# A change to a kernel

A Trainium2 kernel in Tile. Each change is traced through the code before it is run; then its result is given, and at the end why.

## The inputs

From the reference program:

~~~python
D_MODEL = 1024
BATCH = 1
SEQ = 256
DEPTH = 2
CHUNK = 64
N_META = 16
META_PAD = CHUNK - N_META
HEAD_DIM = 64
A_HEADS = 8
IDX_HEADS = 8
IDX_DIM = 64
DSA_MAX_K = 256
A_QBLK = 64
B_HEADS = 8
B_VDIM = 2 * HEAD_DIM
C_HEADS = 8
C_KV_HEADS = 2
C_WINDOW = 128
C_WIN_CHUNKS = C_WINDOW // CHUNK
D_WIDTH = 512
POOL_WINDOWS = (2, 4, 8, 16)
D_GROUP = D_WIDTH // len(POOL_WINDOWS)
D_FF = 2816
EPS = 1e-6
NEG = -1e30
EVEN_SIZES = ([A_HEADS * HEAD_DIM] * 3 + [IDX_HEADS * IDX_DIM, IDX_DIM, IDX_HEADS]
              + [B_HEADS * HEAD_DIM] * 2 + [B_HEADS * B_VDIM] * 2)
EVEN_IN = sum(EVEN_SIZES)
EVEN_OUT = A_HEADS * HEAD_DIM + B_HEADS * B_VDIM
ODD_SIZES = [C_HEADS * HEAD_DIM, C_KV_HEADS * HEAD_DIM, C_KV_HEADS * HEAD_DIM, D_WIDTH]
ODD_IN = sum(ODD_SIZES)
ODD_OUT = C_HEADS * HEAD_DIM + D_WIDTH
N_EVEN = (DEPTH + 1) // 2
N_ODD = DEPTH // 2
kernel_name = "hybrid_streaming_dsa_retention_swa_pool"
_drawn_inputs = setup_inputs
def setup_inputs(seed: int = 0) -> dict:
    key = jax.random.key(seed)
    ks = jax.random.split(key, 21)
    f32 = jnp.float32
    nrm = lambda k, shape, fan: jax.random.normal(k, shape, f32) * fan ** -0.5
    gain = lambda k, shape: 1.0 + 0.05 * jax.random.normal(k, shape, f32)
    return {
        "x": jax.random.normal(ks[0], (BATCH, SEQ, D_MODEL), f32),
        "meta_tokens": jax.random.normal(ks[1], (N_META, D_MODEL), f32),
        "ffn1_norm": gain(ks[2], (DEPTH, D_MODEL)),
        "ffn1_w_in": nrm(ks[3], (DEPTH, D_MODEL, 2 * D_FF), D_MODEL),
        "ffn1_w_out": nrm(ks[4], (DEPTH, D_FF, D_MODEL), D_FF),
        "mix_norm": gain(ks[5], (DEPTH, D_MODEL)),
        "ffn2_norm": gain(ks[6], (DEPTH, D_MODEL)),
        "ffn2_w_in": nrm(ks[7], (DEPTH, D_MODEL, 2 * D_FF), D_MODEL),
        "ffn2_w_out": nrm(ks[8], (DEPTH, D_FF, D_MODEL), D_FF),
        "ev_w_in": nrm(ks[9], (N_EVEN, D_MODEL, EVEN_IN), D_MODEL),
        "ev_a_q_norm": gain(ks[10], (N_EVEN, HEAD_DIM)),
        "ev_a_k_norm": gain(ks[11], (N_EVEN, HEAD_DIM)),
        "ev_w_out": nrm(ks[12], (N_EVEN, EVEN_OUT, D_MODEL), EVEN_OUT),
        "od_w_in": nrm(ks[13], (N_ODD, D_MODEL, ODD_IN), D_MODEL),
        "od_c_q_norm": gain(ks[14], (N_ODD, HEAD_DIM)),
        "od_c_k_norm": gain(ks[15], (N_ODD, HEAD_DIM)),
        "od_c_sinks": 0.5 * jax.random.normal(ks[16], (N_ODD, C_HEADS), f32),
        "od_d_mix": nrm(ks[17], (N_ODD, len(POOL_WINDOWS), D_GROUP, D_GROUP), D_GROUP),
        "od_d_scale": gain(ks[18], (N_ODD, D_WIDTH)),
        "od_w_out": nrm(ks[19], (N_ODD, ODD_OUT, D_MODEL), ODD_OUT),
    }
def setup_inputs(seed=0):
    import zlib
    import numpy as np
    out = dict(_drawn_inputs(seed))
    spreads = {}
    factors = {'ev_a_q_norm': 8.0,
     'ev_a_k_norm': 8.0,
     'od_c_q_norm': 8.0,
     'od_c_k_norm': 8.0,
     'od_c_sinks': 8.0,
     'od_d_scale': 3.092}
    for name, (base, spread) in spreads.items():
        noise = np.random.default_rng([zlib.crc32(name.encode()), seed]).standard_normal(out[name].shape)
        drawn = base * np.exp(spread * noise) if base else spread * noise
        out[name] = __import__('jax').numpy.asarray(drawn.astype(out[name].dtype))
    for name, factor in factors.items():
        out[name] = (out[name] * factor).astype(out[name].dtype)
    return out
~~~

## The kernel

This version passes the check below. Parts that the changes do not touch are left out, as marked.

~~~python
import math
from contextlib import ExitStack
import numpy as np
import concourse.bass as bass
import concourse.tile as tile
from concourse import mybir
from concourse._compat import with_exitstack
from concourse.hw_specs import get_activation_tables
F32 = mybir.dt.float32
F32R = mybir.dt.float32r
AF = mybir.ActivationFunctionType
OP = mybir.AluOpType
AX = mybir.AxisListType
D = 1024
T = 272
META = 16
SEQ = 256
KD = D // 128
FF = 2816
KF = FF // 128
# ... lines 21 to 23 left out
GONE = -3e38
# ... lines 25 to 27 left out
KEYS = ((0, 72), (72, 72), (144, 128))
RKEYS = ((0, 128), (128, 72), (200, 72))
NKEYS = (144, T)
QOFF = (0, 144)
# ... lines 32 to 49 left out
OD_GROUPS = ([("ck", 0), ("cq", 0), ("cv", 0), ("cq", 1), ("cq", 2), ("cq", 3)] + [("dx", i) for i in (3, 2, 1, 0)])
# ... lines 51 to 64 left out
UNIT = 8
# ... lines 66 to 76 left out
CALM = 2500
class Plan:
    FULL, HALF = "full", "half"
    def __init__(self):
        self.free = dict(PE=0.0, DVE=0.0, ACT=0.0, POOL=0.0, SP=0.0)
        self.at = {}
        self.born, self.used, self.last = {}, {}, {}
# ... lines 84 to 106 left out
        self.free[eng] = t + busy
# ... lines 108 to 113 left out
    def tile(self, name, tag, bufs):
        q = self.last.setdefault(tag, [])
        if len(q) >= bufs:
            self.born[name] = self.used.get(q.pop(0), 0.0)
        q.append(name)
    def note(self, eng, op, a, k):
# ... lines 120 to 122 left out
        if "dma" in op:
            out, src = (a[0], a[1]) if len(a) > 1 else (k["out"], k["in_"])
# ... lines 125 to 184 left out
    def tile(self, shape, dt, tag=None, name=None, bufs=1):
        t = self.real.tile(shape, dt, tag=tag, name=name, bufs=bufs) if tag else self.real.tile(shape, dt, name=name)
        if tag:
            self.plan.tile(t.name, tag, bufs)
        return t
class Engines:
    def __init__(self, nc, plan):
        self.nc = nc
        self.tensor, self.vector, self.scalar, self.gpsimd, self.sync = (
            Engine(e, plan, n) for e, n in ((nc.tensor, "PE"), (nc.vector, "DVE"), (nc.scalar, "ACT"),
# ... lines 195 to 197 left out
class Weights:
    RAW, RING, MORE, AHEAD = 3, 6, 4, 4
    def __init__(self, nc, pool, w, plan):
# ... lines 201 to 203 left out
        self.first = [sum(self.sizes[:i]) for i in range(len(self.sizes))]
        self.chunk_of = [c for c, n in enumerate(self.sizes) for _ in range(n)]
        self.raw, self.src, self.parts = {}, {}, {}
        self.halves, self.pool2, self.at = False, None, 0
        self.loaded = self.split_to = self.i = 0
    def load(self, upto):
        while self.loaded < min(upto, len(self.sizes)):
            c = self.loaded
            n = self.sizes[c] * UNIT * 128
            t = self.pool.tile([128, 2 * UNIT * 128], F32, tag="raw", name="raw", bufs=self.RAW)
            ap = bass.AP(tensor=self.w.tensor, offset=self.w.offset + self.first[c] * UNIT * 128 * 128,
# ... lines 215 to 218 left out
    def load_part(self, eng, i, n):
        c, o = divmod(i * 128, 2 * UNIT * 128)
        if o == 0:
            self.raw[c] = self.pool.tile([128, 2 * UNIT * 128], F32, tag="raw", name="raw", bufs=self.RAW)
            self.loaded = c + 1
        eng.dma_start(self.raw[c][:, o:o + n * 128], bass.AP(
            tensor=self.w.tensor, offset=self.w.offset + c * 2 * UNIT * 128 * 128 + o,
            ap=[[2 * UNIT * 128, 128], [1, n * 128]]))
    def split_first(self, i, n):
        u, o = divmod(i, UNIT)
# ... lines 229 to 231 left out
        self.pending[u] = 2 if o + n < UNIT else 1
        self.part(u, slice(o * 128, (o + n) * 128))
    def part(self, u, s):
        src, (hi, lo) = self.src[u], self.parts[u]
        self.nc.scalar.activation(hi[:, s], src[:, s], AF.Copy)
        self.lows.append((u, hi, lambda eng: eng.tensor_tensor(lo[:, s], src[:, s], hi[:, s].bitcast(F32),
                                                               op=OP.subtract)))
        if not self.wait:
            self.low()
    def low(self, upto=None):
        free = self.plan.free
        while self.lows:
            u, hi, f = self.lows[0]
# ... lines 245 to 251 stand in the diff
            self.pending[u] -= 1
            if not self.pending[u]:
                self.done_with(u)
    def lengthen(self, pool):
        self.pool2 = pool
    def open_unit(self, u):
        n = UNIT * 128
        c = self.chunk_of[u]
        self.load(c + 1)
        o = (u - self.first[c]) * n
        self.src[u] = self.raw[c][:, o:o + n]
        pool, name, bufs = self.pool, "", self.RING
# ... lines 264 to 269 left out
    def split(self, goal):
        while self.split_to < min(goal, 2 * N_UNITS):
# ... lines 272 to 276 left out
            self.pending[u] = self.pending.get(u, 2 if not half and n == 1 else 1)
            self.part(u, slice(half * UNIT * 64, (half + n) * UNIT * 64))
    def done_with(self, u):
        c = self.chunk_of[u]
        self.src.pop(u)
# ... lines 282 to 284 left out
    def next(self):
        u, j = divmod(self.i, UNIT)
        if j in (0, UNIT // 2):
# ... lines 288 to 291 left out
        hi, lo = self.parts[u]
        s = slice(j * 128, (j + 1) * 128)
        return hi[:, s], lo[:, s]
class Trunk:
    def __init__(self, tc, ctx, a, out):
        self.plan = Plan()
        self.tc, self.nc, self.a, self.out = tc, Engines(tc.nc, self.plan), a, out
        self.keep = Pool(ctx.enter_context(tc.tile_pool(name="keep", bufs=1)), self.plan)
        self.psum = ctx.enter_context(tc.tile_pool(name="psum", bufs=4, space=bass.MemoryType.PSUM))
        self.ring = Pool(ctx.enter_context(tc.tile_pool(name="ring", bufs=1)), self.plan)
        ctx.enter_context(tc.manual_schedule())
        self.w = Weights(self.nc, self.ring, a["w"], self.plan)
        self.live = self.reserve = 0
# ... lines 305 to 307 left out
    def spawn(self, gen):
        self.tasks.append([self.clock, gen, None])
    def after(self, eng, *aps):
        return lambda: self.plan.ready(eng, aps)
    def calm(self, eng, ns, *aps):
        free = self.plan.free
        return lambda: free[eng] < free["PE"] + ns and self.plan.ready(eng, aps)
    def room(self, k):
        while self.live + k + self.reserve > 8:
            yield 1
# ... lines 318 to 342 left out
    def bank(self, tag):
        self.live += 1
        return self.psum.tile([128, 512], F32, tag="bank", name=tag, bufs=8)
    def mmw(self, ps, hi, lo, start, stop, shared=False):
        mm = self.nc.nc.tensor.matmul
        wh, wl = self.w.next()
        mm(ps, wh, hi, start=start, stop=False, skip_group_check=shared)
        mm(ps, wh, lo, start=False, stop=False, skip_group_check=shared)
        mm(ps, wl, hi, start=False, stop=stop, skip_group_check=shared)
# ... lines 352 to 359 left out
        self.nc.scalar.activation(r0, mean, AF.Ln, bias=self.eps)
        self.nc.scalar.activation(r0, r0, AF.Exp, scale=-0.5)
        return r0, u
    def rsqrt(self, out, mean):
        on = self.nc.vector
        r0, u = self.rsqrt_table(mean)
        on.scalar_tensor_tensor(u, mean, EPS, r0, op0=OP.add, op1=OP.mult)
        on.scalar_tensor_tensor(u, u, -0.5, r0, op0=OP.mult, op1=OP.mult)
        on.scalar_tensor_tensor(out, u, 1.5, r0, op0=OP.add, op1=OP.mult)
    def rsqrt_steps(self, out, mean):
        on = self.nc.vector
# ... lines 371 to 373 left out
        on.scalar_tensor_tensor(u, mean, EPS, u, op0=OP.add, op1=OP.mult)
        on.scalar_tensor_tensor(out, u, -3.0, r0, op0=OP.add, op1=OP.mult)
    def copy(self, *pairs):
        free = self.plan.free
        copy = self.nc.scalar.copy if free["ACT"] < free["DVE"] else self.nc.vector.tensor_copy
        for out, src in pairs:
            copy(out, src)
    def two_parts(self, v):
        hi = self.keep.tile([128, T], F32R, tag="shi", name="shi", bufs=2)[:, :v.shape[-1]]
        self.nc.scalar.activation(hi, v, AF.Copy)
        yield self.after("DVE", hi)
        lo = self.keep.tile([128, T], F32R, tag="slo", name="slo", bufs=2)[:, :v.shape[-1]]
        self.nc.vector.tensor_tensor(lo, v, hi.bitcast(F32), op=OP.subtract)
# ... lines 387 to 396 left out
    def x_lo(self, m, norm, c):
        hi = self.xh[m]
        lo = self.keep.tile([128, T], F32R, tag="xlo", name="xlo", bufs=KD)
# ... lines 400 to 405 left out
        for _ in self.finish_steps(m, ps, coef, norm, c):
# ... lines 407 to 411 left out
        nc.vector.scalar_tensor_tensor(h, ps, coef, h, op0=OP.mult, op1=OP.add)
# ... lines 413 to 428 left out
    def finish2(self, b, ps, norm):
        nc, c, ms = self.nc, slice(META, T), (2 * b, 2 * b + 1)
        two = lambda t: t.rearrange("p (m t) -> p m t", m=2)
        h = two(self.hall[:, NPAR + 2 * b * T:NPAR + 2 * b * T + 2 * T])[:, :, c]
        yield self.after("DVE", ps)
        nc.vector.tensor_tensor(h, two(ps), h, op=OP.add)
# ... lines 435 to 477 left out
        ps = self.bank("sd")[:, :n]
# ... lines 479 to 485 left out
    def start(self):
# ... lines 487 to 496 left out
        ps = self.bank("sd")
        for _ in range(WARM):
# ... lines 499 to 508 left out
        self.ident = keep.tile([128, 128], F32, name="ident")
# ... lines 510 to 530 left out
    def ffn(self, c, next_norm, first=False):
        nc = self.nc
        self.w.halves = False
        with ExitStack() as es:
            hp = Pool(es.enter_context(self.tc.tile_pool(name="ffn", bufs=1)), self.plan)
# ... lines 536 to 540 left out
            def act(j, pg, pu):
# ... lines 542 to 552 left out
                lo = hp.tile([128, T], F32R, tag="hlo", name="hlo", bufs=KF)
# ... lines 554 to 560 left out
            for (p, j), k in (order_ffn_in0 if first else order_ffn_in)():
# ... lines 562 to 565 left out
                while k not in self.x:
                    self.tick()
                hi, lo = self.x[k]
                d = done[p, j] = done.get((p, j), 0) + 1
                self.mmw(banks[p, j], hi[:, c], lo[:, c], d == 1, d == KD)
                if p == 1 and d == KD:
                    self.spawn(act(j, banks.pop((0, j)), banks.pop((1, j))))
            self.x = {}
            for m, k in order_ffn_out():
                if k == 0:
                    ps = self.bank("mm")[:, :n]
                while k not in hid:
                    self.tick()
                hi, lo = hid[k]
                self.mmw(ps, hi[:, c], lo[:, c], k == 0, k == KF - 1)
# ... lines 581 to 583 left out
    def evac(self, ps, pool, tag, bufs, c=slice(0, T)):
        while self.r is None:
            self.tick()
        t = pool.tile([128, T], F32, tag=tag, name=tag, bufs=bufs)
        self.live -= 1
        self.nc.vector.tensor_tensor(t[:, c], ps, self.r[:, c], op=OP.mult)
        return t
    def head_norm(self, raw, gain, pool, exact, put, c=slice(0, T)):
# ... lines 592 to 594 left out
        while self.norms[1] < n - 1:
# ... lines 596 to 599 left out
        if exact:
            yield self.after("PE", sq)
            yield from self.room(1)
            ps = self.bank("sd")[:, :c.stop - c.start]
            nc.tensor.matmul(ps, self.ones[:, 2], sq, start=True, stop=True)
        else:
            yield self.after("ACT", sq)
            parts = yield from self.two_parts(sq)
            yield self.after("PE", parts[1])
            yield from self.room(1)
            ps = self.bank("sd")[:, :c.stop - c.start]
# ... lines 611 to 613 left out
        yield from self.rsqrt_steps(rr, ps)
        self.live -= 1
        yield self.after("DVE", rr)
# ... lines 617 to 619 left out
    def to_tokens(self, raw, put):
        nc = self.nc
        yield self.after("PE", raw)
        yield from self.room(1)
        ps = self.bank("sd")
        for i, (o, n) in enumerate(KEYS):
            nc.tensor.transpose(ps[:n, i * 128:(i + 1) * 128], raw[:, o:o + n], self.ident)
        yield self.after("ACT", ps)
        put(ps)
        self.live -= 1
    def main_bank(self):
# ... lines 631 to 712 stand in the diff
        self.w.halves = True
# ... lines 714 to 720 stand in the diff
            nc.gpsimd.dma_start(cau, a["causal"])
            gq8 = mp.tile([128, 1], F32, name="gq8")
            nc.vector.tensor_scalar(gq8, self.par[:, 48:49], 0.0625, None, op0=OP.mult)
            gk = mp.tile([128, 1], F32, name="gk")
            nc.vector.tensor_scalar(gk, self.par[:, 49:50], -0.5, None, op0=OP.mult)
            vA = mp.tile([128, 3, 512], F32, name="vA")
            kd = mp.tile([128, 128], F32, name="kd")
            vd = mp.tile([128, 512], F32, name="vd")
            nc.gpsimd.memset(kd, 0.0)
            nc.gpsimd.memset(vd, 0.0)
            st = dict(att=0, ret=0, used=0, vA=0, iq=0, silu=0)
            got = {n: {} for n in ("iq", "ak", "aq", "bk", "bq", "bg", "y")}
            for i in range(12):
                got["y"][i] = None
            def y_tile(i):
                if got["y"][i] is None:
                    hi = mp.tile([128, T], F32R, tag=tag, name="yhi", bufs=NB)
                    lo = mp.tile([128, T], F32R, tag=tag, name="ylo", bufs=NB)
                    got["y"][i] = (hi, lo)
                return got["y"][i]
            def put_vA(i):
                def put(ps):
                    s = slice(i * 128, (i + 1) * 128)
                    self.copy((vA[:72, 0:2, s], ps[:72, :256].rearrange("p (t d) -> p t d", t=2)),
                              (vA[:, 2, s], ps[:, 256:384]))
                    st["vA"] += 1
                return put
            bias = []
            def indexer():
                ikw, ik2 = st["ikw"], st["ik2"]
                sc = mp.tile([128, 144 + T], F32, tag="isc", name="isc", bufs=1)
                part = [sc[:, QOFF[t]:QOFF[t] + NKEYS[t]] for t in range(2)]
                yield self.after("PE", ikw)
                yield from self.room(1)
                ps = self.bank("sd")[:, :256]
                for t in range(2):
                    q0 = META + 128 * t
                    nc.tensor.transpose(ps[:, t * 128:(t + 1) * 128], ikw[:, q0:q0 + 128], self.ident)
                yield self.after("DVE", ps)
# ... lines 760 to 762 left out
                self.live -= 1
                for two in ((0, 1), (2, 3)):
                    while two[1] not in got["iq"]:
                        yield 1
                    yield self.after("PE", got["iq"][two[1]], ik2)
                    yield from self.room(4)
                    pss = [self.bank("sd") for _ in range(4)]
                    for i in two:
                        for t in range(2):
                            q0 = META + 128 * t
                            for p in range(2):
                                b = slice(64 * p, 64 * p + 64)
                                nc.tensor.matmul(pss[2 * (i % 2) + p][:, QOFF[t]:QOFF[t] + NKEYS[t]],
                                                 got["iq"][i][b, q0:q0 + 128], (ikw, ik2)[p][b, :NKEYS[t]],
                                                 start=True, stop=True)
                    for j in range(4):
                        rl = mp.tile([128, 144 + T], F32, tag="irl", name="irl", bufs=2)
                        yield self.after("ACT", pss[j])
                        nc.scalar.activation(rl, pss[j][:, :144 + T], AF.Relu)
                        self.live -= 1
                        yield self.after("DVE", rl)
                        hd = 2 * two[0] + j
                        for t in range(2):
                            c = slice(QOFF[t], QOFF[t] + NKEYS[t])
                            nc.vector.scalar_tensor_tensor(sc[:, c], rl[:, c], iws[:, t, hd:hd + 1],
                                                           (sc if hd else msk)[:, c], op0=OP.mult, op1=OP.add)
                m8 = [mp.tile([128, 8], F32, tag="m8", name="m8", bufs=2) for _ in range(2)]
                for rd in range(8):
                    yield self.calm("DVE", CALM, m8[0])
# ... lines 792 to 794 left out
                    yield self.calm("DVE", CALM, m8[1])
                    for t in range(2):
                        nc.vector.match_replace(part[t], m8[t], part[t], GONE)
                    yield W["top_b"]
                nc.vector.tensor_scalar(sc, sc, -2e38, -NEG, op0=OP.is_ge, op1=OP.mult)
                bias.append(sc)
            def meta_attend():
                n = META
                for hd in range(8):
                    i, b = hd // 2, slice(64 * (hd % 2), 64 * (hd % 2) + 64)
                    nc.gpsimd.tensor_copy(kd[b, hd * n:(hd + 1) * n], got["ak"][i][b, :n])
                    nc.sync.dma_start(vd[hd * n:(hd + 1) * n, hd * 64:(hd + 1) * 64], vA[:n, 0, hd * 64:(hd + 1) * 64])
                    yield 3
                yield self.after("PE", kd, *(got["aq"][i] for i in range(4)))
                yield from self.room(1)
                s = mp.tile([128, 8, n], F32, tag="ms", name="ms", bufs=1)
                sm = mp.tile([128, 3, 8], F32, tag="msm", name="msm", bufs=1)
                ps = self.bank("sd")[:, :8 * n]
                for i in range(4):
                    v = slice(2 * i * n, 2 * i * n + 2 * n)
                    nc.tensor.matmul(ps[:, v], got["aq"][i][:, :128], kd[:, v], start=True, stop=True)
                yield self.after("DVE", ps)
                ps3 = ps.rearrange("p (h k) -> p h k", h=8)
                nc.vector.tensor_reduce(sm[:, 0], ps3, AX.X, OP.min)
                nc.vector.tensor_tensor(s, ps3, sm[:, 0].to_broadcast([128, 8, n]), op=OP.subtract)
                self.live -= 1
                yield self.after("ACT", s)
                nc.scalar.activation(s, s, AF.Exp, scale=-1.0)
                yield self.after("DVE", s)
                nc.vector.tensor_reduce(sm[:, 1], s, AX.X, OP.add)
                nc.vector.reciprocal(sm[:, 2], sm[:, 1])
                nc.vector.tensor_tensor(s, s, sm[:, 2].to_broadcast([128, 8, n]), op=OP.mult)
                yield self.after("PE", s)
                yield from self.room(1)
                ps = self.bank("sd")[:, :128]
                nc.tensor.transpose(ps, s.rearrange("p h k -> p (h k)"), self.ident)
                pt = mp.tile([128, n], F32, tag="mpt", name="mpt", bufs=1)
                yield self.after("DVE", ps)
                nc.vector.tensor_copy(pt, ps[:, :n])
                self.live -= 1
                yield self.after("PE", pt)
                yield from self.room(1)
                ps = self.bank("sd")
                for i in range(4):
                    nc.tensor.matmul(ps[:, i * n:(i + 1) * n], vd[:, i * 128:(i + 1) * 128], pt, start=True, stop=True)
                yield self.after("ACT", ps)
                for i in range(4):
                    nc.scalar.activation(y_tile(i)[0][:, :n], ps[:, i * n:(i + 1) * n], AF.Copy)
                yield self.after("DVE", y_tile(3)[0])
                for i in range(4):
                    hi, lo = y_tile(i)
                    v = ps[:, i * n:(i + 1) * n]
                    nc.vector.tensor_tensor(lo[:, :n], v, hi[:, :n].bitcast(F32), op=OP.subtract)
                self.live -= 1
                st["att"] += 1
            def attention():
                while len(got["ak"]) < 4 or len(got["aq"]) < 4 or st["vA"] < 4:
                    yield 1
# ... lines 853 to 865 stand in the diff
                cos, sin = tab[:, 0], tab[:, 1]
# ... lines 867 to 873 stand in the diff
                    yield self.after("POOL", t)
                got[name][g] = out
            kept, half = {}, {}
            def scores():
                for g in range(2):
                    while g not in got["bq"] or g not in got["bk"]:
                        yield 1
                    yield self.after("PE", *got["bq"][g], *got["bk"][g])
                    yield from self.room(4)
                    pss = [self.bank("sd") for _ in range(4)]
                    o = 0
                    for k0, n in RKEYS:
                        for half in range(2):
                            q, k = got["bq"][g][half], got["bk"][g][half]
                            for j in range(4):
                                b = slice(32 * j, 32 * j + 32)
                                nc.tensor.matmul(pss[j][:n, o:o + T - k0], k[b, k0:k0 + n], q[b, k0:T],
                                                 start=(half == 0), stop=(half == 1))
                        o += T - k0
                    for j in range(4):
                        yield self.after("DVE", pss[j])
                        s1 = mp.tile([128, T], F32, tag="rt1", name="rt1", bufs=8)
                        s2 = mp.tile([72, 216], F32, tag="rt2", name="rt2", bufs=8)
                        nc.vector.tensor_tensor(s1, pss[j][:, :T], cau[:, :T], op=OP.mult)
                        nc.vector.tensor_tensor(s2, pss[j][:72, T:T + 216], cau[:72, T:], op=OP.mult)
                        self.live -= 1
                        kept[4 * g + j] = (s1, s2)
            def retain(hd, raw):
                while st["used"] < hd - 1:
                    yield 1
                yield self.after("PE", raw)
                yield from self.room(1)
                vb = mp.tile([128, 3, 128], F32, tag="vb", name="vb", bufs=2)
                ps = self.bank("sd")
                for i, (o, n) in enumerate(RKEYS):
                    nc.tensor.transpose(ps[:n, i * 128:(i + 1) * 128], raw[:, o:o + n], self.ident)
                yield self.after("ACT", ps)
                self.copy((vb[:, 0, :], ps[:, :128]),
                          (vb[:72, 1:3, :], ps[:72, 128:384].rearrange("p (t d) -> p t d", t=2)))
                self.live -= 1
                while not st["silu"] or hd not in kept or st["ret"] < hd - 1:
                    yield 1
                s1, s2 = kept[hd]
                yield self.after("PE", vb, s1, s2)
                yield from self.room(1)
                y = self.bank("sd")[:, :T]
# ... lines 920 to 922 left out
                st["used"] += 1
# ... lines 924 to 926 left out
                yield self.after("ACT", sq)
                parts = yield from self.two_parts(sq)
                yield self.after("PE", parts[1])
                yield from self.room(1)
                ps = self.bank("sd")[:, :T]
                self.sums(ps, self.ones_v, parts)
                rr = mp.tile([128, T], F32, tag="hn_r", name="hn_r", bufs=2)
                yield self.after("ACT", ps)
                yield from self.rsqrt_steps(rr, ps)
                self.live -= 1
# ... lines 937 to 943 stand in the diff
                nc.scalar.activation(hi, yg, AF.Copy)
                yield self.after("DVE", hi)
                nc.vector.tensor_tensor(lo, yg, hi.bitcast(F32), op=OP.subtract)
                st["ret"] += 1
            def gates():
                while st["att"] < 5:
                    yield 1
                yield self.after("ACT", got["bg"][7])
                self.table(SILU)
                for n in range(8):
                    nc.scalar.activation(got["bg"][n], got["bg"][n], AF.Silu)
                    yield self.after("ACT", got["bg"][n])
                self.table(LN_EXP)
                st["silu"] = 1
            def arrive(name, i, ps, cc):
                while self.r is None:
                    yield 1
                yield self.after("DVE", ps, self.r)
# ... lines 962 to 968 stand in the diff
                elif name == "iq":
                    got["iq"][i] = raw
                elif name in ("ak", "aq"):
                    self.spawn(self.head_norm(raw, gk if name == "ak" else gq8, mp, False,
                                              lambda t, n=name, i=i: got[n].__setitem__(i, t)))
                elif name == "av":
                    self.spawn(self.to_tokens(raw, put_vA(i)))
                    if i == 3:
                        self.spawn(attention())
                elif name in ("bk", "bq"):
                    if i % 2:
                        self.spawn(rope(name, i // 2, half.pop(name), raw))
                    else:
                        half[name] = raw
                elif name == "bg":
                    got["bg"][i] = raw
                    if i == 7:
                        self.spawn(gates())
                else:
                    self.spawn(retain(i, raw))
            self.live, self.reserve, self.w.wait = 0, 2, True
            self.spawn(self.norm_soon(c))
            banks, done = {}, {}
            for (name, i), k in order_ev_in():
                g = (name, i)
                cc = cx if name == "iq" else c
                if g not in banks:
                    if g == EV_GROUPS[-1]:
                        self.reserve = 5
                    banks[g] = self.main_bank()[:, :cc.stop - cc.start]
                while k not in self.x:
                    self.tick()
                hi, lo = self.x[k]
                d = done[g] = done.get(g, 0) + 1
                self.mmw(banks[g], hi[:, cc], lo[:, cc], d == 1, d == KD)
                if d == KD:
                    self.spawn(arrive(name, i, banks.pop(g), cc))
            def ready(k):
                return st["att"] >= 5 if k < 4 else st["ret"] >= k - 3
            banks, done = {}, {}
            self.x = {}
            for m, k in order_ev_out():
                while not ready(k):
                    self.tick()
                if m not in banks:
                    banks[m] = self.main_bank()[:, :T]
                    self.reserve = max(0, self.reserve - 1)
                hi, lo = got["y"][k]
                d = done[m] = done.get(m, 0) + 1
                self.mmw(banks[m], hi, lo, d == 1, d == 12)
                if d == 12:
                    self.spawn(self.finish_steps(m, banks.pop(m), 1.0, next_norm, c))
                    self.run_tasks()
            self.w.wait = False
            self.w.low()
    def odd(self, next_norm):
        nc, a = self.nc, self.a
        c, cx = slice(0, T), slice(META, T)
# ... lines 1027 to 1033 stand in the diff
            nc.gpsimd.dma_start(dmix, a["dmix"])
            gq8 = mp.tile([128, 1], F32, name="ogq8")
            nc.vector.tensor_scalar(gq8, self.par[:, 50:51], 0.0625, None, op0=OP.mult)
            gk = mp.tile([128, 1], F32, name="ogk")
            nc.vector.tensor_scalar(gk, self.par[:, 51:52], -0.5, None, op0=OP.mult)
            sinks = mp.tile([128, 8], F32, name="sinks")
            nc.vector.tensor_scalar(sinks, self.par[:, 56:64], -1.0, None, op0=OP.mult)
            vC = mp.tile([128, 3, 128], F32, name="vC")
            st = dict(att=0, vC=0)
            got = {n: {} for n in ("ck", "cq", "dx")}
            ys = []
            for i in range(8):
                ys.append((mp.tile([128, T], F32R, tag="oyhi", name="oyhi", bufs=8),
                           mp.tile([128, T], F32R, tag="oylo", name="oylo", bufs=8)))
            def put_vC(ps):
                self.copy((vC[:72, 0:2, :], ps[:72, :256].rearrange("p (t d) -> p t d", t=2)),
# ... lines 1050 to 1062 stand in the diff
                for lv in range(g + 1):
                    lo += w
                    n = mp.tile([128, T], F32, tag="pw", name="pw", bufs=4)
                    nc.gpsimd.tensor_tensor(n[:, lo:], s[:, lo:], s[:, lo - w:T - w], op=OP.add)
                    s, w = n, 2 * w
                yield self.after("DVE", s)
                y = mp.tile([128, T], F32, tag="py", name="py", bufs=2)
                nc.vector.scalar_tensor_tensor(y[:, cx], s[:, cx], 1.0 / w, x[:, cx], op0=OP.mult, op1=OP.subtract)
                yield self.after("PE", y)
                yield from self.room(1)
                ps = self.bank("sd")[:, :SEQ]
                nc.tensor.matmul(ps, dmix[:, g, :], y[:, cx], start=True, stop=True)
                ds = self.par[:, 52 + g:53 + g]
                hi, lo_ = ys[4 + g]
                yield self.after("ACT", ps)
                nc.scalar.activation(hi[:, cx], ps, AF.Copy, scale=ds)
                yield self.after("DVE", hi)
                nc.vector.scalar_tensor_tensor(lo_[:, cx], ps, ds, hi[:, cx].bitcast(F32),
                                               op0=OP.mult, op1=OP.subtract)
                self.live -= 1
                got["dx"][g] = 1
            def arrive(name, i, ps, cc):
                while self.r is None:
                    yield 1
                yield self.after("DVE", ps, self.r)
                raw = self.evac(ps, mp, tag, NB, cc)
                if name in ("ck", "cq"):
                    self.spawn(self.head_norm(raw, gk if name == "ck" else gq8, mp, False,
                                              lambda t, n=name, i=i: got[n].__setitem__(i, t), cc))
                elif name == "cv":
                    self.spawn(self.to_tokens(raw, put_vC))
                else:
                    self.spawn(pool_mix(i, raw))
            self.live, self.reserve, self.w.wait = 0, 2, True
            self.spawn(self.norm_soon(c))
            self.spawn(attention())
            banks, done = {}, {}
            for (name, i), k in order_od_in():
# ... lines 1101 to 1108 stand in the diff
                hi, lo = self.x[k]
                d = done[g] = done.get(g, 0) + 1
                self.mmw(banks[g], hi[:, cc], lo[:, cc], d == 1, d == KD)
# ... lines 1112 to 1117 stand in the diff
                    self.tick()
                b, half = divmod(m, 2)
                if b not in banks:
                    banks[b] = self.main_bank()
                    self.reserve -= 1
                hi, lo = ys[k]
                d = done[b] = done.get(b, 0) + 1
                self.mmw(banks[b][:, half * SEQ:half * SEQ + SEQ], hi[:, cx], lo[:, cx], d == 1, d > 14, True)
                if d == 16:
                    self.spawn(self.finish2(b, banks.pop(b), next_norm))
                    self.run_tasks()
# ... lines 1129 to 1131 left out
def trunk_kernel(ctx, tc, a, out):
    k = Trunk(tc, ctx, a, out)
    c, cx = slice(0, T), slice(META, T)
# ... lines 1135 to 1142 left out
def _pack_weights(inp):
    blocks = []
    for ph in PHASES:
# ... lines 1146 to 1149 left out
        else:
            w = inp[kind.replace("_", "_w_")][0]
        for g, k in ORDERS[ph[0]]():
# ... lines 1153 to 1168 left out
            elif kind == "od_in":
                if g[0] == "cq":
# ... lines 1171 to 1175 left out
            else:
                s = slice(g * 128, (g + 1) * 128)
# ... lines 1178 to 1191 left out
def _consts():
    pos = np.arange(T)
    inv = (np.float32(1.0) / (np.float32(10000.0) ** (np.arange(0, 64, 2, dtype=np.float32) / np.float32(64))))
# ... lines 1195 to 1201 left out
        for at, f in ((h // 4, up), (2 + h // 4, dn)):
# ... lines 1203 to 1210 left out
    for k0, n in RKEYS:
# ... lines 1212 to 1214 left out
def kernel(**inputs):
# ... lines 1216 to 1238 left out
    for name, v in arrays.items():
        feed[f"in_{name}"] = v
        aps[name] = nc.dram_tensor(f"in_{name}", v.shape, mybir.dt.from_np(v.dtype), kind="ExternalInput").ap()
# ... lines 1242 to 1246 left out
~~~

## The check

Each version is built for the chip and then run in the instruction-level simulator with its race detector on. The run must end, and the outputs must be finite and agree with the reference within bounds. A version can fail by a data race, a semaphore race, a deadlock, NaN or inf, wrong values, a read of memory that it has not written, or a refusal by the build. The simulator fills memory that was never written with NaN and refuses most reads of bytes that still belong to an earlier tile. Tile gives a tile its slot at its first write; tiles of one tag take their slots in the order in which the code first writes them, while other ready work may be reordered; a deadlock over slots is found when the kernel is built.

## Change 1, to the kernel above

~~~diff
--- before.py
+++ after.py
@@ -245,7 +245,8 @@
             eng = self.nc.vector
             if upto is not None and u > upto or upto is None and self.wait and not self.plan.ready(eng.name, [hi]):
                 break
-            if upto is None and u > self.i // UNIT + 2 and free["DVE"] > free["PE"] + CALM:
+            far = u - self.i // UNIT
+            if upto is None and far > 2 and free["DVE"] > free["PE"] + (CALM if far < 5 else 300):
                 break
             self.lows.pop(0)
             f(eng)
@@ -631,82 +632,120 @@
         while self.live >= 8:
             self.tick()
         return self.bank("mm")
-    def attend(self, pool, st, i, qT, kT, v_cols, bias, yhi, ylo, sinks=None):
+    def together(self, jobs, patience):
+        all_of = sum(n for n, _ in jobs)
+        while self.live + all_of + self.reserve > 8 and patience:
+            patience -= 1
+            yield 1
+        for n, f in jobs:
+            yield from self.room(n)
+            f()
+    def attend(self, pool, st, there, q, k, v_cols, bias, y, sinks=None):
         nc = self.nc
         e = int(sinks is not None)
         so = (0, NKEYS[0] + e)
-        s = pool.tile([128, 2, NKEYS[0] + T + 2 * e], F32, tag="at_s", name="at_s", bufs=2)
-        sm = pool.tile([128, 12], F32, tag="at_m", name="at_m", bufs=3)
-        mn, tot, inv = (sm[:, 4 * a:4 * a + 4] for a in range(3))
-        if e:
-            nc.gpsimd.tensor_copy(s[:, :, NKEYS[0]::T + 1], sinks.unsqueeze(2).to_broadcast([128, 2, 2]))
-        yield self.after("PE", qT, kT)
-        yield self.calm("DVE", CALM, qT)
-        yield from self.room(2)
-        pss = [self.bank("sd"), self.bank("sd")]
-        for t in range(2):
-            q0 = META + 128 * t
-            for p in range(2):
-                b = slice(64 * p, 64 * p + 64)
-                nc.tensor.matmul(pss[p][:, QOFF[t]:QOFF[t] + NKEYS[t]], qT[b, q0:q0 + 128], kT[b, :NKEYS[t]],
-                                 start=True, stop=True)
-        yield self.after("DVE", *pss)
-        for t in range(2):
-            nk, o = NKEYS[t], so[t]
-            for p in range(2):
-                a = 2 * t + p
-                nc.vector.tensor_tensor_reduce(s[:, p, o:o + nk], pss[p][:, QOFF[t]:QOFF[t] + nk],
-                                               bias[:, QOFF[t]:QOFF[t] + nk], 1.0,
-                                               sinks[:, p:p + 1] if e else -GONE, OP.add, OP.min, mn[:, a:a + 1])
-            yield self.after("ACT" if t else "DVE", *([s] if t else []))
-        self.live -= 2
-        for t in range(2):
-            for p in range(2):
-                a, v = 2 * t + p, s[:, p, so[t]:so[t] + NKEYS[t] + e]
-                nc.scalar.activation(v, v, AF.Exp, bias=mn[:, a:a + 1], scale=-1.0, accum_out=tot[:, a:a + 1])
-            yield self.after("DVE" if t else "ACT", *([s] if t else []))
-        nc.vector.reciprocal(inv, tot)
-        yield self.after("ACT", inv)
-        for t in range(2):
-            for p in range(2):
-                a, v = 2 * t + p, s[:, p, so[t]:so[t] + NKEYS[t]]
-                nc.scalar.activation(v, v, AF.Copy, scale=inv[:, a:a + 1])
-            yield self.after("PE" if t else "ACT", *([s] if t else []))
-        yield from self.room(3)
-        turned = [self.bank("sd") for _ in range(3)]
-        for t in range(2):
-            for p in range(2):
-                for kt in range(2 + t):
-                    k0, n = KEYS[kt]
-                    ps, c = (turned[t], 2 * p + kt) if kt < 2 else (turned[2], p)
-                    nc.tensor.transpose(ps[:n, c * 128:c * 128 + 128], s[:, p, so[t] + k0:so[t] + k0 + n], self.ident)
-        st["turned"] = nth = st.get("turned", 0) + 1
-        while st.get("pv", 0) < nth - 1:
-            yield 1
-        yield self.after("ACT", *turned, *st.get("last", ()))
-        pt = [pool.tile([72, 512], F32, tag=f"at_p{t}", name=f"at_p{t}", bufs=1) for t in range(2)]
-        pt.append(pool.tile([128, 256], F32, tag="at_p2", name="at_p2", bufs=1))
-        for out, src in zip(pt, (turned[0][:72, :], turned[1][:72, :], turned[2][:, :256])):
-            self.copy((out, src))
-        self.live -= 3
-        yield self.after("PE", *pt)
-        yield from self.room(1)
-        ps = self.bank("sd")[:, :SEQ]
-        for t in range(2):
-            for kt in range(2 + t):
-                n = KEYS[kt][1]
-                for p in range(2):
-                    b = slice(64 * p, 64 * p + 64)
-                    v, c = (pt[t], 2 * p + kt) if kt < 2 else (pt[2], p)
-                    nc.tensor.matmul(ps[b, t * 128:t * 128 + 128], v_cols(kt, n, p), v[:n, c * 128:c * 128 + 128],
-                                     start=(kt == 0), stop=(kt == 1 + t))
-        st["pv"], st["last"] = st.get("pv", 0) + 1, (ps,)
-        yield self.after("ACT", ps)
-        nc.scalar.activation(yhi[:, META:T], ps, AF.Copy)
-        yield self.after("DVE", yhi)
-        nc.vector.tensor_tensor(ylo[:, META:T], ps, yhi[:, META:T].bitcast(F32), op=OP.subtract)
-        self.live -= 1
-        st["att"] += 1
+        before = None
+        def scores(i, out):
+            def f():
+                pss = [self.bank("sd"), self.bank("sd")]
+                for t in range(2):
+                    q0 = META + 128 * t
+                    for p in range(2):
+                        b = slice(64 * p, 64 * p + 64)
+                        nc.tensor.matmul(pss[p][:, QOFF[t]:QOFF[t] + NKEYS[t]], q(i)[b, q0:q0 + 128],
+                                         k(i)[b, :NKEYS[t]], start=True, stop=True)
+                out.append(pss)
+            return f
+        def values(two, pts):
+            def f():
+                ps = self.bank("sd")
+                for j, i in enumerate(two):
+                    for t in range(2):
+                        o = j * SEQ + t * 128
+                        for kt in range(2 + t):
+                            n = KEYS[kt][1]
+                            for p in range(2):
+                                v, c = (pts[j][t], 2 * p + kt) if kt < 2 else (pts[j][2], p)
+                                nc.tensor.matmul(ps[64 * p:64 * p + 64, o:o + 128], v_cols(i, kt, n, p),
+                                                 v[:n, c * 128:c * 128 + 128], start=(kt == 0), stop=(kt == 1 + t))
+                self.spawn(results(two, ps))
+            return f
+        def results(two, ps):
+            for j, i in enumerate(two):
+                hi, lo = y(i)
+                v = ps[:, j * SEQ:j * SEQ + SEQ]
+                yield self.after("ACT", ps)
+                nc.scalar.activation(hi[:, META:T], v, AF.Copy)
+                yield self.after("DVE", hi)
+                nc.vector.tensor_tensor(lo[:, META:T], v, hi[:, META:T].bitcast(F32), op=OP.subtract)
+                st["att"] += 1
+            self.live -= 1
+        for two in ((0, 1), (2, 3)):
+            while not there(two[1]):
+                yield 1
+            ss = [pool.tile([128, 2, NKEYS[0] + T + 2 * e], F32, tag="at_s", name="at_s", bufs=2) for _ in two]
+            sms = [pool.tile([128, 12], F32, tag="at_m", name="at_m", bufs=2) for _ in two]
+            if e:
+                for s, i in zip(ss, two):
+                    nc.gpsimd.tensor_copy(s[:, :, NKEYS[0]::T + 1], sinks(i).unsqueeze(2).to_broadcast([128, 2, 2]))
+            yield self.after("PE", *[f(i) for f in (q, k) for i in two])
+            yield self.calm("DVE", CALM, q(0))
+            pss = []
+            jobs = [(2, scores(i, pss)) for i in two]
+            if before:
+                yield self.after("PE", *[t for pt in before[1] for t in pt])
+                jobs.insert(0, (1, values(*before)))
+            yield from self.together(jobs, 24)
+            for (s, sm, i, ps) in zip(ss, sms, two, pss):
+                mn = sm[:, :4]
+                for t in range(2):
+                    nk, o = NKEYS[t], so[t]
+                    yield self.after("DVE", *ps)
+                    for p in range(2):
+                        a = 2 * t + p
+                        nc.vector.tensor_tensor_reduce(s[:, p, o:o + nk], ps[p][:, QOFF[t]:QOFF[t] + nk],
+                                                       bias[:, QOFF[t]:QOFF[t] + nk], 1.0,
+                                                       sinks(i)[:, p:p + 1] if e else -GONE, OP.add, OP.min,
+                                                       mn[:, a:a + 1])
+                self.live -= 2
+            for s, sm in zip(ss, sms):
+                mn, tot, inv = (sm[:, 4 * a:4 * a + 4] for a in range(3))
+                yield self.after("ACT", s)
+                for t in range(2):
+                    for p in range(2):
+                        a, v = 2 * t + p, s[:, p, so[t]:so[t] + NKEYS[t] + e]
+                        nc.scalar.activation(v, v, AF.Exp, bias=mn[:, a:a + 1], scale=-1.0, accum_out=tot[:, a:a + 1])
+                    yield self.after("DVE" if t else "ACT", *([s] if t else []))
+                nc.vector.reciprocal(inv, tot)
+            for s, sm in zip(ss, sms):
+                yield self.after("ACT", sm)
+                for t in range(2):
+                    for p in range(2):
+                        a, v = 2 * t + p, s[:, p, so[t]:so[t] + NKEYS[t]]
+                        nc.scalar.activation(v, v, AF.Copy, scale=sm[:, 8 + a:9 + a])
+                    yield self.after("ACT")
+            pts = []
+            for s in ss:
+                yield self.after("PE", s)
+                yield from self.room(3)
+                turned = [self.bank("sd") for _ in range(3)]
+                for t in range(2):
+                    for p in range(2):
+                        for kt in range(2 + t):
+                            k0, n = KEYS[kt]
+                            ps, c = (turned[t], 2 * p + kt) if kt < 2 else (turned[2], p)
+                            nc.tensor.transpose(ps[:n, c * 128:c * 128 + 128], s[:, p, so[t] + k0:so[t] + k0 + n],
+                                                self.ident)
+                pt = [pool.tile([72, 512], F32, tag=f"at_p{t}", name=f"at_p{t}", bufs=2) for t in range(2)]
+                pt.append(pool.tile([128, 256], F32, tag="at_p2", name="at_p2", bufs=2))
+                for out, src in zip(pt, (turned[0][:72, :], turned[1][:72, :], turned[2][:, :256])):
+                    yield self.after("ACT", turned[2])
+                    self.copy((out, src))
+                self.live -= 3
+                pts.append(pt)
+            before = two, pts
+        yield self.after("PE", *[t for pt in before[1] for t in pt])
+        yield from self.together([(1, values(*before))], 0)
     def even(self, next_norm):
         nc, a = self.nc, self.a
         c, cx = slice(0, T), slice(META, T)
@@ -714,7 +753,7 @@
         with ExitStack() as es:
             mp = Pool(es.enter_context(self.tc.tile_pool(name="ev", bufs=1)), self.plan)
             tag = "ev_t"
-            NB = 27
+            NB = 25
             msk = mp.tile([128, 144 + T], F32, name="msk")
             nc.gpsimd.dma_start(msk, a["adm"])
             cau = mp.tile([128, T + 216], F32, name="cau")
@@ -853,13 +892,9 @@
                 self.spawn(meta_attend())
                 while not bias:
                     yield 1
-                for i in range(4):
-                    while st.get("turned", 0) < i - 1:
-                        yield 1
-                    hi, lo = y_tile(i)
-                    self.spawn(self.attend(
-                        mp, st, i, got["aq"][i], got["ak"][i],
-                        lambda kt, n, p, i=i: vA[:n, kt, (2 * i + p) * 64:(2 * i + p + 1) * 64], bias[0], hi, lo))
+                self.spawn(self.attend(
+                    mp, st, lambda i: True, got["aq"].get, got["ak"].get,
+                    lambda i, kt, n, p: vA[:n, kt, (2 * i + p) * 64:(2 * i + p + 1) * 64], bias[0], y_tile))
             def rope(name, g, one, two):
                 tab = mp.tile([128, 2, T], F32, tag="tab", name="tab", bufs=2)
                 nc.sync.dma_start(tab, a["tab"][:, 2 * (name == "bk") + g])
@@ -867,7 +902,7 @@
                 yield self.after("POOL", one, two, tab)
                 out = [mp.tile([128, T], F32, tag=tag, name=tag, bufs=NB) for _ in range(2)]
                 for t, x, y, op in ((out[0], one, two, OP.subtract), (out[1], two, one, OP.add)):
-                    u = mp.tile([128, T], F32, tag="sw", name="sw", bufs=2)
+                    u = mp.tile([128, T], F32, tag="sw", name="sw", bufs=1)
                     nc.gpsimd.tensor_tensor(t, x, cos, op=OP.mult)
                     nc.gpsimd.tensor_tensor(u, y, sin, op=OP.mult)
                     nc.gpsimd.tensor_tensor(t, t, u, op=op)
@@ -937,7 +972,7 @@
                 nc.gpsimd.tensor_tensor(rr, rr, got["bg"][hd], op=OP.mult)
                 yield self.after("DVE", rr)
                 hi, lo = y_tile(4 + hd)
-                yg = mp.tile([128, T], F32, tag="ryg", name="ryg", bufs=2)
+                yg = mp.tile([128, T], F32, tag="ryg", name="ryg", bufs=1)
                 nc.vector.scalar_tensor_tensor(yg, y, -0.5, rr, op0=OP.mult, op1=OP.mult)
                 self.live -= 1
                 yield self.after("ACT", yg)
@@ -962,7 +997,7 @@
                 raw = self.evac(ps, mp, tag, NB, cc)
                 if name == "ik":
                     st["ikw"] = raw
-                    st["ik2"] = mp.tile([128, T], F32, name="ik2")
+                    st["ik2"] = mp.tile([128, T], F32, tag=tag, name="ik2", bufs=NB)
                     nc.vector.tensor_copy(st["ik2"][64:128, :], raw[0:64, :])
                     self.spawn(indexer())
                     self.spawn(scores())
@@ -1027,7 +1062,7 @@
         self.w.halves = True
         with ExitStack() as es:
             mp = Pool(es.enter_context(self.tc.tile_pool(name="od", bufs=1)), self.plan)
-            tag, NB = "od_t", 10
+            tag, NB = "od_t", 8
             msk = mp.tile([128, 144 + T], F32, name="omsk")
             nc.gpsimd.dma_start(msk, a["oadm"])
             dmix = mp.tile([128, 4, 128], F32, name="dmix")
@@ -1050,13 +1085,10 @@
                           (vC[:, 2, :], ps[:, 256:384]))
                 st["vC"] = 1
             def attention():
-                for i in range(4):
-                    while i not in got["cq"] or not got["ck"] or not st["vC"] or st.get("turned", 0) < i - 1:
-                        yield 1
-                    self.spawn(self.attend(
-                        mp, st, i, got["cq"][i], got["ck"][0],
-                        lambda kt, n, p: vC[:n, kt, p * 64:(p + 1) * 64],
-                        msk, ys[i][0], ys[i][1], sinks[:, 2 * i:2 * i + 2]))
+                yield from self.attend(
+                    mp, st, lambda i: i in got["cq"] and got["ck"] and st["vC"], got["cq"].get, lambda i: got["ck"][0],
+                    lambda i, kt, n, p: vC[:n, kt, p * 64:(p + 1) * 64], msk, ys.__getitem__,
+                    lambda i: sinks[:, 2 * i:2 * i + 2])
             def pool_mix(g, x):
                 w, s, lo = 1, x, 0
                 yield self.after("POOL", x)
@@ -1101,8 +1133,6 @@
                 g = (name, i)
                 cc = cx if name == "cq" else c
                 if g not in banks:
-                    if g == OD_GROUPS[-1]:
-                        self.reserve = 4
                     banks[g] = self.main_bank()[:, :cc.stop - cc.start]
                 while k not in self.x:
                     self.tick()
@@ -1112,6 +1142,7 @@
                 if d == KD:
                     self.spawn(arrive(name, i, banks.pop(g), cc))
             self.x = {}
+            self.reserve = 4
             banks, done = {}, {}
             for m, k in order_od_out():
                 while (st["att"] < k + 1) if k < 4 else (k - 4 not in got["dx"]):
~~~

### Trace

1. Hunks in order.
   - `low`: changes when a low-part subtraction may be deferred.
   - `attend`: becomes one generator over pairs (0,1), (2,3). `at_s` keeps 2 bufs, `at_m` goes 3 to 2, `at_p0/1/2` go 1 to 2. One PSUM bank now holds the values of two tiles. `together` takes banks for several jobs.
   - `even`: `NB` 27 to 25, `sw` 2 to 1, `ryg` 2 to 1, `ik2` moved into `ev_t`, one spawn for attention.
   - `odd`: `NB` 10 to 8, new attention call, `reserve = 4` moved from the last group to after the projections.

2. `low`. With `far >= 5` the loop breaks when DVE is 300 ns behind PE, and at 3 or 4 at CALM. `upto` calls skip this test because it requires `upto is None`. Only the issue moment moves. The forced call still drains `lows` in order.

3. Names. `scores(i, out)` appends to `pss`, and `together` runs every `f()` before the zip reads `pss`. `values` inserted at 0 does not append, so the order (two[0], two[1]) holds. Even passes `got["aq"].get` and `got["ak"].get`; attention waits for 4 of each. Odd's `there(two[1])` checks cq 1 or 3. The groups give cq in the order 0,1,2,3, but `got` is filled when head_norm ends. The `norms` wait there keeps heads nearly in sequence, and its body is partly left out.

4. Does a pair's tile reuse block itself? `at_s`: pair 0 allocates two, and the transposes that last read them are issued before `before = two, pts`. Pair 1's first write comes later in odd (gpsimd sinks) and in even (tensor_tensor_reduce). `at_m`: the last read is `scale=sm[:, 8 + a:9 + a]`, also earlier. `at_p*`: pair 0 fills both bufs, `values(*before)` is issued inside pair 1's `together`, and pair 1's copies follow. All three close in program order.

5. PSUM values bank. j=0 writes columns 0-255 and j=1 256-511, so 512 fp32 is one 2 KiB bank. For each (j,t), p=0 uses partitions 0-63 and p=1 uses 64-127. The Trainium skill's PSUM page says a first matmul clears bits per bank and written quadrants, not data. The p groups lie in disjoint quadrants, and each (j,t) chain ends at `stop=(kt == 1 + t)` before the next starts. No partial sum is open when bits are cleared.

6. Results. ACT writes hi[:, 16:272], then DVE writes lo. Columns 0-15 come from meta_attend in even. Even reaches att = 4 + 1 = 5, as `ready` wants. In odd the out phase uses `cx`, so columns 0-15 are not read. `live`: values adds 1, and results subtracts 1 once per pair. Scores add 4 and subtract 2 twice. Turned adds and subtracts 3. Balanced.

7. Bank starvation in odd. Pair jobs hold 2 and ask for 2. With reserve 2: 2+2+2 = 6. With reserve 4: 2+2+4 = 8, allowed by `> 8`. Each main bank trades one reserve, so the sum stays 4. Turned: 3+4 = 7. An outstanding values bank is returned by its own task. No circular hold.

8. Bank starvation in even. After `g == EV_GROUPS[-1]`, reserve is 5. If the first scores hold 2 then, the second `room(2)` sees 2+2+5 = 9 > 8 and spins. `ready` needs att >= 5 for k < 4, and ret needs silu, which needs att >= 5, so no main bank would lower reserve. This is a real trap if the second pair starts that late. Does it? There are 41 projection groups (iq 4, ik 1, ak, aq, av, bk, bq 4 each, bg 8, bv 8), each 24 matmuls of up to 272 columns: at least 24*272/2.4 ns, about 2.7 us, near 110 us in all. The indexer needs iq and 8 rounds of short DVE ops on 144 and 272 columns, tens of us. The EV_GROUPS order is left out. If ak, aq and av stand early, both pairs get their scores well before the last group. The trap is open in principle and depends on timing.

9. `ev_t` at 25. When retain hd writes y(4+hd), the live tiles are 8 attention y parts, 2(hd+1) retain y parts and 7-hd bg: 17+hd, at most 24 at hd = 7. The bg of hd itself is read by gpsimd before `y_tile`. That leaves one slot. Earlier, ak and aq (8), y (8) and bg (8) would make 24, so aq/ak must be released by pair 1's scores before bv raws gather. That is again order, not a printed count. `ik2` writes only partitions 64-127, and its matmul reads slice b = 64-127 (p = 1). It is released after the indexer.

10. `sw` = 1: u is written, then consumed by the third gpsimd op, with no yield between. The next u follows. Closes.

11. `ryg` = 1. `st["ret"] < hd - 1` lets two retains run. Retains 0 and 1 both leave their wait at `silu = 1`. yg0 is written on DVE; ACT reads it, then DVE's lo subtraction reads it, with two yields between. If yg1's write is issued in that window, it waits on DVE for a slot whose last reader stands behind it: a deadlock at build. The window is about one DVE op plus one ACT op of 272 columns, near 1 us. The lag of retain 1 is set by ACT (Ln, Exp), two DVE ops in `rsqrt_steps`, and a gpsimd product near 0.6 us. Those in sequence give roughly 1 us or more. The margin is thin but leans to the safe side; the yields of `rsqrt_steps` are left out.

12. Odd `NB` 8 against 10 tiles (ck, 4 cq, cv, 4 dx). The ninth needs one freed: cv is freed after its transposes, and dx3 and dx2 after pool_mix. to_tokens needs only room(1) with reserve 2, and cv is the third group. Slots come from a free pool, so ck living long does not matter. Likely fine.

13. Space in even, bytes per partition: at_p +5120; `NB` -2176, `sw` -1088, `ryg` -1088, `ik2` -1088, at_m about -48 before padding. Net -368, so no growth. Odd: +5120 - 2176, under 3 KiB; its total cannot be formed, but its rings are much smaller than even's.

14. Weighing. Dataflow, PSUM groups and new tags close by printed lines. What remains is deadlock by issue timing: ryg with one buffer first, the even reserve of 5 next, then ev_t at 25. None is certain on the printed lines. The riskiest new access is the yg write, covered only by the stagger that the shared ACT, DVE and POOL stages before it impose. The forecast is a pass by a small margin, with deadlock as the main alternative.

Verdict before the run: it passes the check (chance of passing: 57 in 100).

### Result

The version deadlocked.

~~~text
DeadlockException: Deadlock detected!
Tile ryg_4639 (needed by I-4640, InstTensorScalarPtr from kernel.py::178) is waiting for a slot of tag 'ryg' (without tag= or offset=, a tile's tag is its name) of pool 'ev' (bufs=1); all of that tag's slots are held by ryg_4630.
Tile raw_4831 (needed by I-4832, InstDMACopy from kernel.py::178) is waiting for a slot of tag 'raw' (without tag= or offset=, a tile's tag is its name) of pool 'ring' (bufs=3); all of that tag's slots are held by raw_4458, raw_4549, raw_4716.
If the tiles on a line above must be live at the same time, raise bufs= for their tag or give some of them another tag.
  line 1274, in kernel: with tile.TileContext(nc) as tc:
~~~

## Trying a fix

Step 11 found this fault: `ryg_4639` is the next retain's `yg`, whose write I-4640 on DVE waits for `ryg_4630`, whose last reader stands behind it. `raw_4831` likely waits on DVE subtractions stuck there. The product needs no tile of its own: it can overwrite `rr`.

~~~diff
--- before.py
+++ after.py
@@ -973,11 +973,10 @@
                 yield self.after("DVE", rr)
                 hi, lo = y_tile(4 + hd)
-                yg = mp.tile([128, T], F32, tag="ryg", name="ryg", bufs=1)
-                nc.vector.scalar_tensor_tensor(yg, y, -0.5, rr, op0=OP.mult, op1=OP.mult)
+                nc.vector.scalar_tensor_tensor(rr, y, -0.5, rr, op0=OP.mult, op1=OP.mult)
                 self.live -= 1
-                yield self.after("ACT", yg)
-                nc.scalar.activation(hi, yg, AF.Copy)
+                yield self.after("ACT", rr)
+                nc.scalar.activation(hi, rr, AF.Copy)
                 yield self.after("DVE", hi)
-                nc.vector.tensor_tensor(lo, yg, hi.bitcast(F32), op=OP.subtract)
+                nc.vector.tensor_tensor(lo, rr, hi.bitcast(F32), op=OP.subtract)
                 st["ret"] += 1
             def gates():
~~~

At most two retains pass `st["ret"] < hd - 1` at once, and `hn_r` has two slots. `silu` waits for all attention, so the head norms should be done with `hn_r` by then. Each retain's last read of `rr` is issued before `ret` grows. Dropping `ryg` frees 1088 bytes per partition. The main risks are a hidden deadlock over `ev_t` at 25 and a shifted issue order; a pass is likelier. Chance of passing: 73 in 100.

The patched version passed the check.

The run confirms the cure, in the simulator and not on a chip. Each `retain` now keeps its product in `rr`, so two `hn_r` slots meet a gate that admits two tasks. No order is added and every part of the change but the `ryg` buffer stays. An `hn_r` slot is held longer, until the `lo` subtraction. That head norms are done with `hn_r` by then rests partly on left-out lines.

## Why change 1 failed

The deciding rule, from the stated check, is that a tile takes its slot at its first write. That write waits for the earlier holder's last use, and under `manual_schedule()` a last use issued later on the same engine cannot overtake it. Before the change `ryg` had `bufs=2`, and the gate `st["ret"] < hd - 1` admits two retains, because `ret` rises only after `lo` is issued. Two slots covered every overlap.

On a chip. The build stops while the instructions are being ordered, so no program exists and nothing reaches a chip.

The trace in hindsight. Step 11 went wrong. It found the exact cycle, "a deadlock at build", then set it aside because "The margin is thin but leans to the safe side". It assumed that two retains stay about 1 us apart through `rsqrt_steps`. No printed line holds them apart: the generators resume when `self.after` says ready, and the gates on `st["used"]` and `st["ret"]` each admit two. Comparing that two with the new count of one was possible before the run. Step 14 likewise rested the pass on the stagger.

The suspicion that step 14 ranks next, step 8's reserve of 5 against a pair's scores, stands unchanged in the patched version and did not stop it. Step 9's 17+hd, at most 24, leaves out `bv` raws that still wait at the `used` gate, but the patched version passes with `NB = 25`. Step 13's sums recount correctly: -368 in even, and +2944 bytes in odd before `at_m`.

To carry over. When a change lowers `bufs` of a tag written inside a yielding task, compare the new count with how many such tasks the gate admits between first write and last read. If the earlier last read, or anything that it needs, can be issued behind the later write in an in-order engine queue, an estimated time lag does not close the risk.
